# A change to a kernel

A Trainium2 kernel in raw Bass. Each change is traced through the code before it is run; then its result is given, and at the end why.

## The inputs

From the reference program:

~~~python
D_MODEL = 1024
BATCH = 1
SEQ = 128
DEPTH = 1
DEC_BATCH = 1
DEC_SEQ = 1024
PAST_LEN = 128
GRID_W = 64
GLA_HEADS = 4
GLA_KEY = D_MODEL // 2
GLA_VAL = D_MODEL
GLA_DK = GLA_KEY // GLA_HEADS
GLA_DV = GLA_VAL // GLA_HEADS
GATE_RANK = 16
GLA_TAU = 16.0
GLA_CHUNK = 64
S5_WIDTH = D_MODEL
S5_GROUP = 16
S5_GROUPS = S5_WIDTH // S5_GROUP
S5_STATE = 64
S5_CHUNK = 128
LRU_WIDTH = 3 * D_MODEL // 2
LRU_BLOCK = 128
LRU_BLOCKS = LRU_WIDTH // LRU_BLOCK
LRU_CONV = 4
LRU_C = 8.0
MLP_HIDDEN = 4 * D_MODEL
ALPHA = (2.0 * DEPTH) ** 0.25
BETA = (8.0 * DEPTH) ** -0.25
IN_WIDTHS = (GLA_KEY, GLA_KEY, GLA_VAL, GLA_VAL, 2 * GATE_RANK, S5_WIDTH, LRU_WIDTH, LRU_WIDTH, 3 * D_MODEL)
IN_COLS = sum(IN_WIDTHS)
kernel_name = "hybrid_gla_s5_rglru_flow_step"
F32 = jnp.float32
~~~

The reference program's inputs, by name, type and shape:

~~~text
x_prompt: float32 [1, 128, 1024]
x_sample: float32 [1, 1024, 1024]
state_gla: float32 [1, 1, 2, 4, 128, 256]
state_s5_re: float32 [1, 1, 2, 64, 64]
state_s5_im: float32 [1, 1, 2, 64, 64]
state_lru: float32 [1, 1, 2, 1536]
c: float32 [1, 1024]
c_ctx: float32 [1024]
w_ada: float32 [1, 1024, 6144]
b_ada: float32 [1, 6144]
w_in: float32 [1, 1024, 10272]
gla_w_gate: float32 [1, 2, 16, 512]
gla_b_gate: float32 [1, 2, 512]
gla_norm_g: float32 [1, 1024]
s5_lam_re: float32 [1, 2, 64, 64]
s5_lam_im: float32 [1, 2, 64, 64]
s5_log_step: float32 [1, 2, 64]
s5_b_re: float32 [1, 64, 64, 16]
s5_b_im: float32 [1, 64, 64, 16]
s5_c_re: float32 [1, 64, 16, 64]
s5_c_im: float32 [1, 64, 16, 64]
s5_d: float32 [1, 1024]
s5_w_glu: float32 [1, 1024, 1024]
lru_conv_w: float32 [1, 4, 1536]
lru_conv_b: float32 [1, 1536]
lru_w_a: float32 [1, 2, 12, 128, 128]
lru_b_a: float32 [1, 2, 1536]
lru_w_i: float32 [1, 2, 12, 128, 128]
lru_b_i: float32 [1, 2, 1536]
lru_lam: float32 [1, 2, 1536]
w_br_gla: float32 [1, 1024, 1024]
w_br_s5: float32 [1, 1024, 1024]
w_br_lru: float32 [1, 1536, 1024]
w_out: float32 [1, 1024, 1024]
ln1_g: float32 [1, 1024]
ln1_b: float32 [1, 1024]
ln2_g: float32 [1, 1024]
ln2_b: float32 [1, 1024]
w_mlp_in: float32 [1, 1024, 4096]
w_mlp_out: float32 [1, 4096, 1024]
~~~

## The kernel

This version passes the check below. Parts that the changes do not touch are left out, as marked.

~~~python
from contextlib import ExitStack
import numpy as np
import concourse.bass as bass
from concourse import mybir
F32 = mybir.dt.float32
F32R = mybir.dt.float32r
I32 = mybir.dt.int32
ALU = mybir.AluOpType
ACT = mybir.ActivationFunctionType
P = 128
D = 1024
KD = D // P
TC = 128
TS = 1024
T = TC + TS
NB = 3
BW = T // NB
# ... lines 18 to 21 left out
HEADS = 4
DK = 128
# ... lines 24 to 28 left out
LBLK = 12
CONV = 4
LRU_C = 8.0
NMOD1 = 2 * KD
# ... lines 33 to 35 left out
LXS = TC + 5
XCW = LXW - CONV + 1
XCS = LXS - LXC
GROUPS = 64
S5P = 64
S5I = 16
SCH = 8
NCH = T // SCH
# ... lines 44 to 46 left out
HG = 4
NHG = HID // P // HG
UW = 1024
# ... lines 50 to 60 left out
    def __init__(self, eng, sem, i=0, per=0):
        self.eng, self.sem, self.base, self.per, self.n = eng, sem, i * per, per, 0
    def mark(self, ins):
        ins.then_inc(self.sem, 1)
        self.n += 1
# ... lines 66 to 80 left out
class Early:
    COLS = 4 * T + HEADS * DK + 4 * HEADS + NPAIR + T // 2 + 2 * UW
    def __init__(self, nc, ctx):
        def sb(name, shape, dt=F32):
            return ctx.enter_context(nc.sbuf_tensor(name, shape, dt))
        self.glr, self.q = sb("glr", [P, T]), sb("q", [P, T])
        self.wgate = sb("wgate", [P, HEADS, DK])
        self.params = sb("gla_params", [P, HEADS, 4])
        self.qd, self.ki = sb("qd0", [P, T]), sb("ki0", [P, T])
# ... lines 90 to 95 stand in the diff
        self.zero = ctx.enter_context(nc.sbuf_tensor("zero", [P, 1], F32))[:, 0:1]
        self.psum = ctx.enter_context(nc.psum_tensor("bank", [P, 8 * 512], F32))
        self.bank = [self.psum[:, i * 512:(i + 1) * 512] for i in range(8)]
        self.stage, self.sems = 1, []
    def weight_buffers(self, ctx):
        self.raw, self.hi, self.lo = ([ctx.enter_context(self.nc.sbuf_tensor(f"w{self.stage}_{part}{s}", [P, UW], dt)) for s in range(2)]
                                      for part, dt in (("raw", F32), ("hi", F32R), ("lo", F32R)))
    def sem(self, name):
        self.sems.append(self.nc.alloc_semaphore(name=f"stage{self.stage}_{name}"))
        return self.sems[-1]
    def end_stage(self):
        self.nc.clear_and_free_semaphores(self.sems)
        self.nc.all_engine_barrier()
        self.stage, self.sems = self.stage + 1, []
def low_parts(pool, lo, raw, hi):
    for x in range(0, UW, UW // 4):
        part = slice(x, x + UW // 4)
        ins = pool.tensor_tensor(lo[:, part], raw[:, part], hi[:, part].bitcast(F32), ALU.subtract)
    return ins
class Stream:
    def __init__(self, core, name):
        self.core = core
        self.raw, self.hi, self.lo = [r[:] for r in core.raw], core.hi, core.lo
        self.raw_in = [core.sem(f"{name}_raw_in{s}") for s in range(2)]
        self.hi_done = core.sem(f"{name}_hi_done")
        self.split_done = core.sem(f"{name}_split_done")
        self.proj_done = core.sem(f"{name}_proj_done")
        self.bank_free = [core.sem(f"{name}_bank_free{s}") for s in range(2)]
# ... lines 124 to 128 left out
    def load(self, sync, u, par, src, width=UW):
        sync.wait_ge(self.split_done, u + 1)
        sync.dma_start(self.raw[par][:, 0:width], src).then_inc(self.raw_in[par], 16)
    def split(self, pool, u, par, q, groups_before, width=UW, used=None):
        pool.wait_ge(self.raw_in[par], 16 * q + 16)
        if used is None:
            pool.wait_ge(self.proj_done, groups_before + PROJ0)
        else:
            pool.wait_ge(used[0], used[1])
        w = slice(0, width)
        pool.tensor_tensor(self.hi[par][:, w], self.raw[par][:, w], self.core.zero.to_broadcast([P, width]),
                           ALU.add).then_inc(self.hi_done, 1)
        pool.wait_ge(self.hi_done, u + 1)
        pool.tensor_tensor(self.lo[par][:, w], self.raw[par][:, w], self.hi[par][:, w].bitcast(F32),
                           ALU.subtract).then_inc(self.split_done, 1)
# ... lines 144 to 151 left out
    def project(self, pe, u, par, q, rhi, rlo, set_=None, nk=KD, k0=0, wait_split=True, start=True, stop=True,
                free=None):
# ... lines 154 to 168 left out
def modulate_and_lru(core, hhi, hlo, mod, lctx, gctx):
    nc, dram = core.nc, core.dram
    with ExitStack() as ctx:
        ctx.callback(core.end_stage)
        def sb(name, shape, dt=F32):
            return ctx.enter_context(nc.sbuf_tensor(name, shape, dt))
        def sem(name):
            return core.sem(name)
        NSR, NSC = 4, 5
        S = Stream(core, "lru")
        with ExitStack() as early:
            def tmp_sb(name, shape):
                return early.enter_context(nc.sbuf_tensor(name, shape, F32))
# ... lines 182 to 184 left out
            crow = tmp_sb("crow", [P, 2, D])
# ... lines 186 to 190 left out
        s5_lam = lctx.enter_context(nc.sbuf_tensor("lam", [P, 3, GROUPS], F32))
# ... lines 192 to 198 left out
        it = [sb(f"it{d}", [P, T]) for d in range(2)]
# ... lines 200 to 210 left out
        bada = sb("bada", [P, NMOD1])
# ... lines 212 to 225 left out
        cvec_in, small_in, crow_in, silu_done, row_used, col_used, pos_done, h_done, hi_done, lo_done = (
            sem(n) for n in ("cvec_in", "small_in", "crow_in", "silu_done", "row_used", "col_used", "pos_done", "h_done", "hi_done",
                             "lo_done"))
# ... lines 229 to 254 left out
                def load_row(m):
                    if m >= NSR:
                        sync.wait_ge(row_used, 2 * (m - NSR + 1))
                    sync.dma_start(wrow[m % NSR][:], dram["w_ada_rows"][m]).then_inc(wrow_in[m % NSR], 16)
# ... lines 259 to 678 left out
def gla(core, hhi, hlo, pre, lam):
    nc, dram = core.nc, core.dram
    with ExitStack() as ctx:
        ctx.callback(core.end_stage)
        def sb(name, shape, dt=F32):
            return ctx.enter_context(nc.sbuf_tensor(name, shape, dt))
        def sem(name):
            return core.sem(name)
        S = Stream(core, "gla")
# ... lines 688 to 721 left out
        y_out = [sem(f"y_out{b}") for b in range(NB)]
# ... lines 723 to 726 left out
        LAST = HEADS - 1
# ... lines 728 to 733 left out
        SLOT = [0, 1, 0, 2, 1]
# ... lines 735 to 807 left out
        def last_use(u):
            kind, h, w = UNITS[u]
            if kind == "v":
                key = ("value", h, 0, NPAIR - 1)
                return AT_STEP[key], item_mm, ITEM[key] + 1
            n = FIRST_BAND[UNITS[u]] + NB - 1
            return AT_STEP[n] if n >= PRE_BANDS else BEFORE, band_mm, n + 1
        USED = {u: last_use(max(x for x in range(u) if SLOT[x] == SLOT[u])) for u in range(5, len(SLOT))}
        USED[4] = (BEFORE, band_mm, FIRST_BAND["q", 0, 0] + NB)
# ... lines 817 to 837 left out
        with nc.Block() as block:
# ... lines 839 to 850 left out
                def load(u):
                    src = dram["gla_units"][u] if u < len(UNITS) else dram["s5_units"][u - len(UNITS)]
                    S.load(sync, u, u % 2, src)
# ... lines 854 to 1124 left out
            def _(dve):
# ... lines 1126 to 1296 left out
                normalise(LAST, 2)
                resonate(LAST, 4)
                resonate(LAST, 5)
G4 = 4
# ... lines 1301 to 1307 stand in the diff
        def sb(name, shape, dt=F32):
            return ctx.enter_context(nc.sbuf_tensor(name, shape, dt))
        def sem(name):
            return core.sem(name)
        H1, H2 = slice(0, S5P), slice(S5P, P)
        UNITS_U, UNITS_G = KD, 3 * KD
        UNITS = UNITS_U + UNITS_G
        BANDS_U = NB * UNITS_U
        LEAD = 8
        HELD = 2
        LAST = NBT
        RESET = (NCC, NCS)
        S = Stream(core, "s5")
        S.raw, S.hi, S.lo = S.raw[::-1], S.hi[::-1], S.lo[::-1]
# ... lines 1322 to 1328 left out
        fins = sb("s5_fins", [P, 2, GROUPS])
# ... lines 1330 to 1333 left out
        with ExitStack() as early:
            def tmp_sb(name, shape):
                return early.enter_context(nc.sbuf_tensor(name, shape, F32))
# ... lines 1337 to 1373 left out
        yb = [sb(f"yb{s}", [P, G4, NCH]) for s in range(2)]
        kst = [sb(f"kst{s}", [32, G4, KW]) for s in range(2)]
# ... lines 1376 to 1394 stand in the diff
            return bank[:, :, 0:2 * NCH].rearrange("p b (g c) -> p b g c", c=NCH)
# ... lines 1396 to 1419 left out
        with nc.Block() as block:
            @block.sync
            def _(sync):
# ... lines 1423 to 1485 left out
                for n in range(LAST + 1):
                    for u in units_from(n):
                        load_unit(u)
                    if n + 1 < NBT:
# ... lines 1490 to 1492 left out
                        if n >= 1:
                            sync.wait_ge(rot_done, n)
                        load_tab(n + 1)
                    if n < NBT:
                        sync.wait_ge(item_free, K_ITEM[n] + 1)
                        kd = dram["kd"][n * G4:(n + 1) * G4].rearrange("g j d i -> j g (d i)")
                        ks = kst[n % 2]
                        sync.dma_start(kd[:, :, SCH * S5I:(2 * SCH - 1) * S5I],
# ... lines 1501 to 1507 stand in the diff
                            dst = dram["y_d"][m * G4 * S5I:(m + 1) * G4 * S5I].rearrange("(g i) t c -> i g t c", i=S5I)[:, :, t, :]
                            sync.dma_start(dst, yb[m % 2][t * S5I:(t + 1) * S5I]).then_inc(y_out[m % 2], 16)
                    if n < NBT:
                        sync.wait_ge(kd_out, 32 * n + 32)
                        if n >= 2:
                            sync.wait_ge(item_done, Y_ITEM[n - 2] + 1 + 1)
# ... lines 1514 to 1524 stand in the diff
                st = Chain(pool, pool_s)
                def input_weights(n):
                    gs = slice(n * G4, (n + 1) * G4)
# ... lines 1528 to 1554 left out
                for n in range(LAST + 1):
# ... lines 1556 to 1559 left out
                    if n + 2 < NBT:
# ... lines 1561 to 1566 stand in the diff
                    u, b = divmod(n, NB)
                    par = u % 2
                    if b == 0:
                        pe.wait_ge(S.split_done, u + 3)
# ... lines 1571 to 1573 left out
                    cols = slice(b * BW, (b + 1) * BW)
# ... lines 1575 to 1579 left out
                    mm.then_inc(band_done, 1)
# ... lines 1581 to 1665 left out
            def _(act):
# ... lines 1667 to 1776 left out
                for n in range(LAST + 1):
                    for b in bands(n, 0):
                        evac_gate(b)
                    if n + 1 < NBT:
                        evac_t(n + 1)
                    for b in bands(n, 1):
# ... lines 1783 to 1788 stand in the diff
                            b_blocks(n + 1)
                    for b in bands(n, 2):
                        evac_gate(b)
                    if n + 1 < NBT:
                        decay(n + 1)
                    if n:
# ... lines 1795 to 1800 stand in the diff
                TT, TS_, STT = dve.tensor_tensor, dve.tensor_scalar, dve.scalar_tensor_tensor
                M, A_, SB = ALU.mult, ALU.add, ALU.subtract
                re, im = lam[:, 0, :], lam[:, 1, :]
# ... lines 1804 to 1964 left out
                def states(n):
# ... lines 1966 to 1985 left out
                    dve.sem_inc(scan_done, 1)
# ... lines 1987 to 1997 left out
                    dve.sem_inc(rot_done, 1)
                for n in range(NBT):
                    if n == 1:
# ... lines 2001 to 2024 stand in the diff
        crow, wrow = scr[:, 0:2 * D], scr[:, 2 * D:3 * D]
        junk = core.psum[:, 6 * 512:8 * 512]
        NLATE = 6 * KD - NMOD1
        dot, bada = sb("mrg_dot", [P, NLATE, 2]), sb("mrg_bada", [P, NLATE])
        crow_in, crow_silu, row_in, row_used, bada_in = (
            sem(n) for n in ("crow_in", "crow_silu", "row_in", "row_used", "bada_in"))
# ... lines 2031 to 2035 left out
        gt = [sb(f"gt{s}", [P, T]) for s in range(2)]
        (used, filled, hi_f, glu_done, dve_s, merged_done) = (
            sem(n) for n in ("used", "filled", "hi_f", "glu_done", "dve_s", "merged_done"))
        yin_in = [sem(f"yin_in{s}") for s in range(4)]
        y_out = [sem(f"y_out{s}") for s in range(2)]
        gt_in = [sem(f"gt_in{s}") for s in range(2)]
# ... lines 2042 to 2053 left out
        (ln_in, const_done, vis_mm, act_free, dve_free, mixed, pos_added, xs_done, mean_mm, cent_done, sq_done, qs_done, var_mm,
         rs_done, xh_done, t_done, h_hi, lo_done, xa_done, ahi_done, alo_done, out_done, sum_s, y_stored) = (
            sem(n) for n in ("ln_in", "const_done", "vis_mm", "act_free", "dve_free", "mixed", "pos_added", "xs_done", "mean_mm",
                             "cent_done", "sq_done", "qs_done", "var_mm", "rs_done", "xh_done", "t_done", "h_hi", "lo_done",
# ... lines 2058 to 2063 stand in the diff
        U0 = UNIT[OUT]
        OUT_UNITS = [(4, 0), (5, 1), (0, 2), (1, 3), (2, 4), (3, 5), (6, 0), (7, 1), (4, 0), (5, 1), (6, 0), (7, 1)]
        M0 = U0 + len(OUT_UNITS)
        UG = 2 * HG
        END = M0 + UG * NHG
        SLOT = {U0 + n: slot for n, (_, slot) in enumerate(OUT_UNITS)}
# ... lines 2070 to 2075 left out
        for b, order in enumerate(OUT_ORDER):
# ... lines 2077 to 2102 left out
        for u in range(M0 - 4, END):
            before = [w for w in range(U0, u) if SLOT[w] == SLOT[u]]
# ... lines 2105 to 2110 left out
        def source(u):
            if u < M0:
                return dram["w_out"][OUT_UNITS[u - U0][0]]
            return dram["mlp_units"][u - M0]
        def band_cols(b):
            return slice(b * BW, (b + 1) * BW)
# ... lines 2117 to 2159 stand in the diff
                lo, hi = (x.rearrange("p (c t) -> p c t", t=SCH) for x in (lo, hi))
            dve.tensor_tensor(lo, src, hi, ALU.subtract).then_inc(filled, 1)
        with nc.Block() as block:
            @block.sync
# ... lines 2164 to 2172 stand in the diff
                def lru_units(m):
# ... lines 2174 to 2205 stand in the diff
                    sync.wait_ge(filled, FILL[OUT] + m + 1)
                    sync.dma_start(x1[:, m, :], dram["x_t"][m]).then_inc(x_in[m], 16)
                load(U0)
                load(U0 + 1)
# ... lines 2210 to 2229 left out
                def store_y(b, k0, k1):
                    sync.dma_start(dram["y"].rearrange("k p t -> p k t")[:, k0:k1, band_cols(b)],
                                   x1[:, k0:k1, band_cols(b)]).then_inc(y_stored, 16)
# ... lines 2233 to 2240 left out
                sync.wait_ge(last_done, 2)
                store_y(NB - 1, KD - 2, KD)
# ... lines 2243 to 2263 stand in the diff
                for u in range(U0, END):
                    pool.wait_ge(S.hi_done, u + 1)
                    pool.tensor_tensor(WLO[SLOT[u]], S.raw[u % 2], WHI[SLOT[u]].bitcast(F32),
                                       ALU.subtract).then_inc(S.split_done, 1)
                for n in range(TAIL, len(VISITS)):
# ... lines 2269 to 2273 left out
                    if m == 1:
                        ins = pool.tensor_tensor(xs, x1[:, 0, band_cols(b)], xk, ALU.add)
                    elif m:
                        pool.wait_ge(tail_sum, (KD - 2) * b + m - 1)
                        ins = pool.tensor_tensor(xs, xs, xk, ALU.add)
                    if m:
                        ins.then_inc(tail_sum, 1)
            @block.tensor
            def _(pe):
# ... lines 2283 to 2372 left out
                mean(2 * NB - 1, NB - 1)
# ... lines 2374 to 2399 stand in the diff
                    for b in range(NB):
# ... lines 2401 to 2419 stand in the diff
                        act.wait_ge(used, USED0 + USED[OUT] - (8 if u == U0 else 0))
                    else:
                        before = [w for w in range(U0, u) if SLOT[w] == SLOT[u]]
                        done = LAST_USE[before[-1]] if before else AT["in", NHG - 1, HG - 1, NB - 1]
                        act.wait_ge(vis_mm, done + 1)
                    act.activation(WHI[SLOT[u]], S.raw[u % 2], ACT.Copy).then_inc(S.hi_done, 1)
# ... lines 2426 to 2468 left out
                def high(b, ks):
                    for k in ks:
# ... lines 2471 to 2474 left out
                        ins.then_inc(t_done, 1)
                    for k in ks:
                        act.wait_ge(t_done, KD * b + k + 1)
                        act.activation(yhi[:, k, band_cols(b)], sq[:, k, :], ACT.Copy).then_inc(h_hi, 1)
# ... lines 2479 to 2486 left out
                for m in range(KD):
                    if m == KD - 1:
                        unit_hi(U0)
                        unit_hi(U0 + 1)
# ... lines 2491 to 2497 stand in the diff
                unit_hi(U0 + 3)
# ... lines 2499 to 2544 left out
                    final(NB - 1, k)
# ... lines 2546 to 2568 stand in the diff
                    dve.wait_ge(row_in, 16 * a + 16)
                    for c in range(2):
                        dve.scalar_tensor_tensor(junk, wrow, 1.0, crow[:, c * D:(c + 1) * D], ALU.mult, ALU.mult,
                                                 accum_out=dot[:, a, c:c + 1]).then_inc(row_used, 1)
                        dve.wait_ge(row_used, 2 * a + c + 1)
                def modulation():
                    dve.wait_ge(bada_in, 16)
                    st(dve.tensor_tensor(mod[:, NMOD1:6 * KD, :], dot[:], bada[:].unsqueeze(2).to_broadcast([P, NLATE, 2]), ALU.add))
                    st(dve.tensor_scalar(mod[:, 4 * KD:5 * KD, :], mod[:, 4 * KD:5 * KD, :], 1.0, None, ALU.add))
                def norm_vectors():
# ... lines 2579 to 2583 left out
                    st(dve.tensor_tensor(bmod, bmod, mod[:, 3 * KD:4 * KD, :], ALU.add))
                    dve.sem_inc(ln_made, 1)
                def gated(ph, m):
# ... lines 2587 to 2593 stand in the diff
                        if ph == LRU:
                            ins = dve.tensor_tensor(dst, bk, g, ALU.mult)
                            ins.then_inc(S.bank_free[par], 1)
                        else:
                            st(dve.tensor_tensor(g, bk, g, ALU.mult))
                            dve.tensor_tensor(dst, dst, g, ALU.add).then_inc(S.bank_free[par], 1)
                    dve.wait_ge(S.bank_free[par], 3 * (4 * ph + m // 2) + 6)
# ... lines 2601 to 2631 stand in the diff
                def add_grid(n):
# ... lines 2633 to 2762 left out
                for k in range(KD - 2, KD):
                    dve.wait_ge(xh_done, KD * (2 * NB - 1) + k + 1)
                    xk = x1[:, k, band_cols(NB - 1)]
                    dve.tensor_scalar(xk, xk, lnp[:, 2, k:k + 1], lnp[:, 3, k:k + 1], ALU.mult, ALU.add).then_inc(last_done, 1)
def build(nc, dram):
# ... lines 2768 to 2773 stand in the diff
            core.weight_buffers(hctx)
            with ExitStack() as lctx:
# ... lines 2776 to 2785 stand in the diff
def tables():
    quarter = D // 4
# ... lines 2788 to 2796 left out
def layout(a):
    f = {n: np.asarray(v) for n, v in a.items()}
    cols = np.cumsum((0, 512, 512, 1024, 1024, 32, 1024, 1536, 1536, 3072))
    w_in = f["w_in"][0]
    part = [w_in[:, cols[n]:cols[n + 1]] for n in range(9)]
    q, k, v, r, glr, u, lx, ly, gates = part
# ... lines 2803 to 2845 left out
    for i in range(S5I):
        skip[:, i, :, i] = f["s5_d"][0].reshape(GROUPS * S5I // P, P // S5I, S5I)[:, :, i].T
# ... lines 2848 to 2857 stand in the diff
        return np.ascontiguousarray(vec.reshape(KD, P).T)
# ... lines 2859 to 2874 left out
    arrays, dram = {}, {}
    for name, a in layout(inputs).items():
        arrays[f"in_{name}"] = a
        dram[name] = nc.dram_tensor(f"in_{name}", a.shape, mybir.dt.from_np(a.dtype), kind="ExternalInput").ap()
    for name, shape in SCRATCH.items():
        dram[name] = nc.dram_tensor(f"mid_{name}", shape, F32, kind="Internal").ap()
    for name, shape in OUTPUTS.items():
        dram[name] = nc.dram_tensor(f"out_{name}", shape, F32, kind="ExternalOutput").ap()
# ... lines 2883 to 2889 left out
~~~

## The check

Each version is built for the chip and then run in the instruction-level simulator with its race detector on. The run must end, and the outputs must be finite and agree with the reference within bounds. A version can fail by a data race, a semaphore race, a deadlock, NaN or inf, wrong values, a read of memory that it has not written, or a refusal by the build. The simulator fills memory that was never written with NaN and refuses most reads of bytes that still belong to an earlier tile.

## Change 1, to the kernel above

~~~diff
--- before.py
+++ after.py
@@ -90,6 +90,26 @@
         self.mids = sb("mids0", [P, NPAIR])
         self.run = sb("run", [P, T], mybir.dt.bfloat16)
         self.hi, self.lo = sb("gla_hi", [P, UW], F32R), sb("gla_lo", [P, UW], F32R)
+class Merge:
+    LEAD = 2
+    def __init__(self, nc, ctx):
+        def sb(name, shape, dt=F32):
+            return ctx.enter_context(nc.sbuf_tensor(name, shape, dt))
+        self.nc = nc
+        self.x1 = sb("x1", [P, KD, T])
+        self.raw, self.hi, self.lo = ([sb(f"mw_{part}{s}", [P, UW], dt) for s in range(2)]
+                                      for part, dt in (("raw", F32), ("hi", F32R), ("lo", F32R)))
+        self.y = sb("mrg_y", [P, LBLK, 2, T], F32R)
+        self.cols = KD * T + 6 * UW + 2 * LBLK * T
+        self.yb = None
+    def alloc_sems(self):
+        def sem(name):
+            return self.nc.alloc_semaphore(name=f"lead_{name}")
+        self.y_out = [sem(f"y_out{s}") for s in range(2)]
+        self.y_in = [sem(f"y_in{k}") for k in range(KD)]
+        self.w_in = [sem(f"w_in{s}") for s in range(2)]
+        self.w_hi, self.w_lo, self.y_hi, self.y_lo = (sem(n) for n in ("w_hi", "w_lo", "y_hi", "y_lo"))
+        self.sems = self.y_out + self.y_in + self.w_in + [self.w_hi, self.w_lo, self.y_hi, self.y_lo]
 class Core:
     def __init__(self, nc, ctx, dram):
         self.nc, self.ctx, self.dram = nc, ctx, dram
@@ -1301,7 +1321,7 @@
 NBT = GROUPS // G4
 LAGS = SCH + 1
 KW = SCH * S5I
-def s5_and_gates(core, hhi, hlo, lam):
+def s5_and_gates(core, hhi, hlo, lam, merge):
     nc, dram = core.nc, core.dram
     with ExitStack() as ctx:
         ctx.callback(core.end_stage)
@@ -1376,19 +1396,22 @@
         v = sb("s5v", [P, 2, G4, NCH])
         (p_in, act_p, trig, dve_s, pw_done, pq_done, bb_done, lag_mm, lag_done, lag_out, tab_done, tab_in0, tab_in1,
          band_done, band_free, item_done, item_free, w_done, w_free, wt_done, ca_done, pool_s, coef_done, bblk_done,
-         scan_done, rot_done, fin_s, hn_done, kd_out, y_out0, y_out1, fin_out, const_done) = (
+         scan_done, rot_done, fin_s, hn_done, kd_out, fin_out, const_done) = (
             sem(n) for n in (
                 "p_in", "act_p", "trig", "dve_s", "pw_done", "pq_done", "bb_done", "lag_mm", "lag_done", "lag_out",
                 "tab_done", "tab_in0", "tab_in1", "band_done", "band_free", "item_done", "item_free", "w_done", "w_free",
                 "wt_done", "ca_done", "pool_s", "coef_done", "bblk_done", "scan_done", "rot_done", "fin_s", "hn_done",
-                "kd_out", "y_out0", "y_out1", "fin_out", "const_done"))
+                "kd_out", "fin_out", "const_done"))
         blk_clear = sem("blk_clear")
         tab_out = [sem(f"tab_out{s}") for s in range(2)]
         ub_in = [sem(f"ub_in{s}") for s in range(3)]
         wia_in = [sem(f"wia_in{s}") for s in range(2)]
         u_st = [sem(f"u_st{s}") for s in range(2)]
         gate_out = [sem(f"s5_gate_out{s}") for s in range(2)]
-        tab_in, y_out = [tab_in0, tab_in1], [y_out0, y_out1]
+        tab_in = [tab_in0, tab_in1]
+        merge.alloc_sems()
+        y_out, merge.yb = merge.y_out, yb[(NBT - 1) % 2]
+        GATED = 3 + BANDS_U + NB * UNITS_G
         bank_r = core.psum[:, 4 * 512:6 * 512].rearrange("p (b x) -> p b x", b=2)
         bank_i = core.psum[:, 6 * 512:8 * 512].rearrange("p (b x) -> p b x", b=2)
         def w_view(bank):
@@ -1501,7 +1524,17 @@
                                        ks[0:S5I, :, 0:(SCH - 1) * S5I]).then_inc(kd_out, 16)
                         sync.dma_start(kd[:, :, 0:(SCH - 1) * S5I],
                                        ks[S5I:2 * S5I, :, S5I:SCH * S5I]).then_inc(kd_out, 16)
-                    if n:
+                    if n == LAST:
+                        sync.wait_ge(band_done, GATED)
+                        def lead_tile(k):
+                            sync.dma_start(merge.x1[:, k, :], dram["y_lru"][k + 1]).then_inc(merge.y_in[k], 16)
+                        sync.dma_start(merge.raw[0][:], dram["w_br_lru"][0][:, 0:UW]).then_inc(merge.w_in[0], 16)
+                        for k in range(3):
+                            lead_tile(k)
+                        sync.dma_start(merge.raw[1][:, 0:4 * P], dram["w_br_lru"][0][:, UW:UW + 4 * P]).then_inc(merge.w_in[1], 16)
+                        for k in range(3, KD):
+                            lead_tile(k)
+                    elif n:
                         sync.wait_ge(item_free, Y_ITEM[n - 1] + 1 + 1)
                         m = n - 1
                         for t in range(SCH):
@@ -1514,11 +1547,8 @@
                         for s in range(SCH):
                             d0 = (SCH - 1 - s) * S5I
                             sync.dma_start(wias[n % 2][s * S5I:(s + 1) * S5I], kd[:, :, d0:d0 + P]).then_inc(wia_in[n % 2], 16)
-                sync.wait_ge(fin_s, 2 * NBT)
-                sync.dma_start(dram["new_s5"], fins[:]).then_inc(fin_out, 16)
                 sync.wait_ge(fin_out, 16)
                 for s in range(2):
-                    sync.wait_ge(y_out[s], 128 * (NBT // 2))
                     sync.wait_ge(gate_out[s], 16 * (UNITS_G // 2))
             @block.gpsimd
             def _(pool):
@@ -1561,6 +1591,11 @@
                         input_weights(n + 2)
                     splits(bands(n, 2))
                     splits(bands(n, 3))
+                pool.wait_ge(merge.w_hi, 1)
+                low_parts(pool, merge.lo[0], merge.raw[0], merge.hi[0]).then_inc(merge.w_lo, 1)
+                pool.wait_ge(merge.w_hi, 2)
+                pool.tensor_tensor(merge.lo[1][:, 0:4 * P], merge.raw[1][:, 0:4 * P], merge.hi[1][:, 0:4 * P].bitcast(F32),
+                                   ALU.subtract).then_inc(merge.w_lo, 1)
             @block.tensor
             def _(pe):
                 def band(n):
@@ -1783,6 +1818,13 @@
                         evac_gate(b)
                     if n:
                         resets(n - 1)
+                    if n == LAST:
+                        act.wait_ge(fin_s, 2 * NBT)
+                        act.dma_start(dram["new_s5"], fins[:]).then_inc(fin_out, 16)
+                        act.wait_ge(merge.w_in[0], 16)
+                        act.activation(merge.hi[0][:], merge.raw[0][:], ACT.Copy).then_inc(merge.w_hi, 1)
+                        act.wait_ge(merge.y_in[0], 16)
+                        act.activation(merge.y[:, 0, 0, :], merge.x1[:, 0, :], ACT.Copy).then_inc(merge.y_hi, 1)
                     if n < NBT:
                         evac_k(n)
                         if n + 1 < NBT:
@@ -1795,6 +1837,11 @@
                         evac_y(n - 1)
                     for b in bands(n, 3):
                         evac_gate(b)
+                for k in range(1, Merge.LEAD):
+                    act.wait_ge(merge.y_in[k], 16)
+                    act.activation(merge.y[:, k, 0, :], merge.x1[:, k, :], ACT.Copy).then_inc(merge.y_hi, 1)
+                act.wait_ge(merge.w_in[1], 16)
+                act.activation(merge.hi[1][:, 0:4 * P], merge.raw[1][:, 0:4 * P], ACT.Copy).then_inc(merge.w_hi, 1)
             @block.vector
             def _(dve):
                 st = Chain(dve, dve_s)
@@ -2001,24 +2048,29 @@
                         dve.wait_ge(const_done, 1)
                     output_weights(n)
                     states(n)
-def merge_and_mlp(core, mod, x1):
+                for k in range(Merge.LEAD):
+                    dve.wait_ge(merge.y_hi, k + 1)
+                    dve.tensor_tensor(merge.y[:, k, 1, :], merge.x1[:, k, :], merge.y[:, k, 0, :].bitcast(F32),
+                                      ALU.subtract).then_inc(merge.y_lo, 1)
+def merge_and_mlp(core, mod, merge):
     nc, dram = core.nc, core.dram
     with ExitStack() as ctx:
         ctx.callback(core.end_stage)
+        core.sems += merge.sems
         def sb(name, shape, dt=F32):
             return ctx.enter_context(nc.sbuf_tensor(name, shape, dt))
         def sem(name):
             return core.sem(name)
         USED0 = 9
-        GLU, LRU, GLA_, S5_, OUT = range(5)
-        ORDER = [list(range(8)), [8, 9, 10, 11, 0, 1, 2, 3, 4, 5, 6, 7], [8, 9, 10, 11, 0, 1, 2, 3],
-                 [4, 5, 6, 7, 8, 9, 10, 11], list(range(8))]
-        USED = [0, 64, 160, 224, 288]
-        FILL = [0, 8, 20, 28, 36]
-        UNIT = [0, 8, 24, 32, 40]
+        LRU, GLU, GLA_, S5_, OUT = range(5)
+        ORDER = [list(range(12)), list(range(8)), [8, 9, 10, 11, 0, 1, 2, 3], [4, 5, 6, 7, 8, 9, 10, 11], list(range(8))]
+        USED = [0, 96, 160, 224, 288]
+        FILL = [0, 12, 20, 28, 36]
+        UNIT = [0, 16, 24, 32, 40]
+        x1 = merge.x1
+        core.raw, core.hi, core.lo = merge.raw, merge.hi, merge.lo
         S = Stream(core, "mrg")
-        yhi = sb("yhi", [P, LBLK, T], F32R)
-        ylo = sb("ylo", [P, LBLK, T], F32R)
+        yhi, ylo = merge.y[:, :, 0, :], merge.y[:, :, 1, :]
         yin_mem = sb("yin", [P, 4 * T])
         yin = [yin_mem[:, s * T:(s + 1) * T] for s in range(4)]
         scr = sb("mrg_scr", [P, 3 * D])
@@ -2058,6 +2110,8 @@
                              "xa_done", "ahi_done", "alo_done", "out_done", "sum_s", "y_stored"))
         sd_s, ln_made, tail_sum, last_done = sem("sd_s"), sem("ln_made"), sem("tail_sum"), sem("last_done")
         x_in = [sem(f"x_in{m}") for m in range(KD)]
+        GATED = {LRU: 0, GLA_: 1, S5_: 2}
+        WEIGHTS = {GLU: "w_glu", GLA_: "w_br_gla", S5_: "w_br_s5"}
         WHI = [S.hi[0][:], S.hi[1][:]] + [yhi[:, n, 0:UW] for n in (8, 9, 10, 11, 0, 1)]
         WLO = [S.lo[0][:], S.lo[1][:]] + [ylo[:, n, 0:UW] for n in (8, 9, 10, 11, 0, 1)]
         OUT_ORDER = [[4, 5, 0, 1, 2, 3, 6, 7], [6, 7, 0, 1, 2, 3, 4, 5], [4, 5, 0, 1, 6, 7, 2, 3]]
@@ -2117,43 +2171,48 @@
         def parts(b):
             return [(0, 0, TC), (1, TC, BW)] if b == 0 else [(1, b * BW, (b + 1) * BW)]
         loads = []
-        for ph, name, off in ((LRU, "y_lru", 1), (GLA_, "y_gla", 2), (S5_, "y_s5", 0)):
+        for ph, name, off in ((LRU, "y_lru", 1), (GLU, "y_d", 0), (GLA_, "y_gla", 2), (S5_, "y_s5", 0)):
             for k, slot in enumerate(ORDER[ph]):
-                tile = slot if ph == LRU else k
-                loads.append((name, tile + off, slot))
+                loads.append((name, k + off, slot))
         def last_use(ph, slot):
             k = len(ORDER[ph])
             return USED0 + USED[ph] + 7 * k + ORDER[ph].index(slot) + 1
-        free_at = ([None] * 4 + [last_use(GLU, s) for s in range(8)] + [last_use(LRU, s) for s in (8, 9, 10, 11, 0, 1, 2, 3)]
-                   + [last_use(LRU, s) for s in (4, 5, 6, 7)] + [last_use(GLA_, s) for s in (8, 9, 10, 11)])
+        free_at = ([None] * 12 + [last_use(LRU, s) for s in range(8)] + [last_use(LRU, s) for s in (8, 9, 10, 11)]
+                   + [last_use(GLU, s) for s in range(8)] + [last_use(GLA_, s) for s in (8, 9, 10, 11)])
+        def ring(f):
+            return f % 4, 16 * (f // 4 - 1)
         def turned(tile):
             return tile[:].rearrange("p (t c) -> p c t", t=SCH)
-        def issue(act, n):
-            if n < len(loads):
-                name, tile, _ = loads[n]
-                act.dma_start(yin[n % 4][:], dram[name][tile]).then_inc(yin_in[n % 4], 16)
-        def fill_act(act, n, src=None, slot=None, f=None):
+        def issue(act, f):
+            if f < len(loads):
+                name, tile, _ = loads[f]
+                src = dram[name][tile] if name != "y_d" else dram[name][tile * P:(tile + 1) * P].rearrange("p t c -> p (t c)")
+                if name == "y_s5":
+                    act.wait_ge(y_out[tile % 2], 16 * (tile // 2 + 1))
+                act.dma_start(yin[f % 4][:], src).then_inc(yin_in[f % 4], 16)
+        def raw_tile(f):
+            if f < KD:
+                return x1[:, f, :]
+            return turned(yin[f % 4]) if loads[f][0] == "y_d" else yin[f % 4][:]
+        def fill_act(act, f, src=None, slot=None):
             if src is None:
-                _, _, slot = loads[n]
-                f = n + 8
-                if 1 <= n < 4:
-                    act.wait_ge(filled, f)
-                    issue(act, n + 3)
-                elif n >= 6:
+                src, slot = raw_tile(f), loads[f][2]
+                if f >= 14:
                     act.wait_ge(filled, f - 1)
-                    issue(act, n + 2)
-                act.wait_ge(yin_in[n % 4], 16 * (KD // 4 + n // 4 + 1))
-                if free_at[n] is not None:
-                    act.wait_ge(used, free_at[n])
-                src = yin[n % 4][:]
+                    issue(act, f + 2)
+                if f < KD:
+                    act.wait_ge(merge.y_in[f], 16)
+                else:
+                    act.wait_ge(yin_in[f % 4], ring(f)[1])
+                if free_at[f] is not None:
+                    act.wait_ge(used, free_at[f])
             dst = yhi[:, slot, :]
             if len(src.shape) == 3:
                 dst = dst.rearrange("p (c t) -> p c t", t=SCH)
             act.activation(dst, src, ACT.Copy).then_inc(hi_f, 1)
-        def fill_dve(dve, n, src=None, slot=None, f=None):
+        def fill_dve(dve, f, src=None, slot=None):
             if src is None:
-                _, _, slot = loads[n]
-                f, src = n + 8, yin[n % 4][:]
+                src, slot = raw_tile(f), loads[f][2]
             dve.wait_ge(hi_f, f + 1)
             lo, hi = ylo[:, slot, :], yhi[:, slot, :].bitcast(F32)
             if len(src.shape) == 3:
@@ -2164,9 +2223,9 @@
             def _(sync):
                 S.prime(sync)
                 sync.sem_inc(used, USED0)
-                with sync.Fori(0, 4) as i:
-                    for j in range(2):
-                        S.load(sync, 2 * i + j, j, dram["w_glu"][bass.ds(2 * i + j, 1)].rearrange("a p n -> (a p) n"))
+                sync.sem_inc(S.split_done, 2)
+                sync.sem_inc(S.raw_in[0], 16)
+                sync.sem_inc(S.raw_in[1], 16)
                 def tile_of(src, idx, q, par):
                     sync.wait_ge(S.bank_free[par], 3 * q + 3)
                     sync.dma_start(gt[par][:], dram[src][bass.ds(idx, 1)].rearrange("a p n -> (a p) n")).then_inc(gt_in[par], 16)
@@ -2174,32 +2233,59 @@
                     w = dram["w_br_lru"][bass.ds(m, 1)].rearrange("a p n -> (a p) n")
                     S.load(sync, UNIT[LRU] + 2 * m, 0, w[:, 0:UW])
                     S.load(sync, UNIT[LRU] + 2 * m + 1, 1, w[:, UW:UW + 4 * P], 4 * P)
+                def tile_unit(ph, m, par):
+                    S.load(sync, UNIT[ph] + m, par, dram[WEIGHTS[ph]][bass.ds(m, 1)].rearrange("a p n -> (a p) n"))
                 def load_row(a, used_rows):
                     if used_rows is not None:
                         sync.wait_ge(row_used, used_rows)
                     sync.dma_start(wrow, dram["w_ada_rows"][bass.ds(NROW + a, 1)].rearrange("a p n -> (a p) n")).then_inc(row_in, 16)
-                lru_units(0)
+                for f in range(KD, LBLK):
+                    sync.dma_start(yin[f % 4][:], dram["y_lru"][f + 1]).then_inc(yin_in[f % 4], 16)
                 lru_units(1)
+                tile_of("gates", 2 * KD, 0, 0)
+                tile_of("gates", 2 * KD + 1, 0, 1)
+                last = NBT - 1
+                for t in range(SCH):
+                    dst = dram["y_d"][last * G4 * S5I:(last + 1) * G4 * S5I].rearrange("(g i) t c -> i g t c", i=S5I)[:, :, t, :]
+                    sync.dma_start(dst, merge.yb[t * S5I:(t + 1) * S5I]).then_inc(merge.y_out[last % 2], 16)
+                sync.dma_start(crow, dram["crow"].rearrange("c d -> (c d)").partition_broadcast(P)).then_inc(crow_in, 16)
+                sync.dma_start(bada[:], dram["bada"][:, NMOD1:6 * KD]).then_inc(bada_in, 16)
+                for m in range(2, 4):
+                    lru_units(m)
+                    tile_of("gates", 2 * KD + m, m // 2, m % 2)
+                load_row(0, None)
+                lru_units(4)
+                tile_of("gates", 2 * KD + 4, 2, 0)
+                for m in range(5, KD):
+                    lru_units(m)
+                    tile_of("gates", 2 * KD + m, m // 2, m % 2)
+                    for a in (2 * m - 9, 2 * m - 8):
+                        load_row(a, 2 * a)
+                for m in range(2):
+                    tile_unit(GLU, m, m)
+                load_row(7, 14)
+                for m in range(2, KD):
+                    tile_unit(GLU, m, m % 2)
+                    load_row(6 + m, 12 + 2 * m)
+                for m in range(2):
+                    tile_unit(GLA_, m, m)
+                    load_row(14 + m, 28 + 2 * m)
                 for s in range(2):
                     sync.wait_ge(y_out[s], 16 * (KD // 2))
-                tile_of("gates", 2 * KD, 4, 0)
-                load_row(0, None)
-                tile_of("gates", 2 * KD + 1, 4, 1)
-                load_row(1, 2)
-                load_row(2, 4)
+                for m in range(2):
+                    tile_of("gates", m, 4 * GLA_, m)
+                load_row(16, 32)
+                load_row(17, 34)
                 with sync.Fori(1, 4) as i:
                     for j in range(2):
-                        lru_units(2 * i + j)
-                        tile_of("gates", 2 * KD + 2 * i + j, 4 + i, j)
-                        for x in range(2):
-                            load_row(4 * i + 2 * j + x - 1, 8 * i + 4 * j + 2 * x - 2)
-                load_row(2 * KD - 1, 4 * KD - 2)
-                for ph, w, src, t0, a0 in ((GLA_, "w_br_gla", "gates", 0, 2 * KD), (S5_, "w_br_s5", "gates", KD, 3 * KD)):
-                    with sync.Fori(0, 4) as i:
-                        for j in range(2):
-                            S.load(sync, UNIT[ph] + 2 * i + j, j, dram[w][bass.ds(2 * i + j, 1)].rearrange("a p n -> (a p) n"))
-                            tile_of(src, t0 + 2 * i + j, 4 * ph + i, j)
-                            load_row(a0 + 2 * i + j, 2 * a0 + 4 * i + 2 * j)
+                        tile_unit(GLA_, 2 * i + j, j)
+                        tile_of("gates", 2 * i + j, 4 * GLA_ + i, j)
+                        load_row(2 * KD + 2 * i + j, 4 * KD + 4 * i + 2 * j)
+                with sync.Fori(0, 4) as i:
+                    for j in range(2):
+                        tile_unit(S5_, 2 * i + j, j)
+                        tile_of("gates", KD + 2 * i + j, 4 * S5_ + i, j)
+                        load_row(3 * KD + 2 * i + j, 6 * KD + 4 * i + 2 * j)
                 def load(u):
                     S.load(sync, u, u % 2, source(u))
                 def load_x(m):
@@ -2243,21 +2329,17 @@
                 sync.wait_ge(y_stored, 32 * NB + 16)
             @block.gpsimd
             def _(pool):
+                pool.sem_inc(S.hi_done, 2)
                 pool.memset(eps[:], LN_EPS).then_inc(const_done, 1)
                 def split(u, par, q, used_at, width=UW):
                     S.split(pool, u, par, q, None, width, (used, used_at + USED0))
-                with pool.Fori(0, 4) as i:
-                    for j in range(2):
-                        split(2 * i + j, j, i, 16 * i + 8 * j - 8)
-                with pool.Fori(0, 4) as i:
-                    for j in range(2):
-                        before = USED[LRU] + 24 * i + 12 * j
-                        split(UNIT[LRU] + 4 * i + 2 * j, 0, 4 + 2 * i + j, before - 4)
-                        split(UNIT[LRU] + 4 * i + 2 * j + 1, 1, 4 + 2 * i + j, before, 4 * P)
-                for ph in (GLA_, S5_):
+                for m in range(1, KD):
+                    split(UNIT[LRU] + 2 * m, 0, m, 12 * m - 4)
+                    split(UNIT[LRU] + 2 * m + 1, 1, m, 12 * m, 4 * P)
+                for ph in (GLU, GLA_, S5_):
                     with pool.Fori(0, 4) as i:
                         for j in range(2):
-                            extra = 4 if ph == GLA_ and j == 0 else 0
+                            extra = 4 if ph == GLU and j == 0 else 0
                             split(UNIT[ph] + 2 * i + j, j, UNIT[ph] // 2 + i, USED[ph] + 16 * i + 8 * j - 8 + extra)
                 pool.wait_ge(row_used, 2 * NLATE)
                 pool.memset(ones, 1.0 / D).then_inc(const_done, 1)
@@ -2374,26 +2456,21 @@
                 variance(2 * NB - 1)
             @block.scalar
             def _(act):
-                def issue_s5(k):
-                    act.dma_start(yin[k % 4][:], dram["y_d"][k * P:(k + 1) * P].rearrange("p t c -> p (t c)")).then_inc(yin_in[k % 4], 16)
-                for k in range(4):
-                    issue_s5(k)
-                act.dma_start(crow, dram["crow"].rearrange("c d -> (c d)").partition_broadcast(P)).then_inc(crow_in, 16)
-                act.dma_start(bada[:], dram["bada"][:, NMOD1:6 * KD]).then_inc(bada_in, 16)
-                for k in range(KD):
-                    if k >= 2 and k + 2 < KD:
-                        act.wait_ge(filled, k - 1)
-                        issue_s5(k + 2)
-                    act.wait_ge(yin_in[k % 4], 16 * (k // 4 + 1))
-                    fill_act(act, None, turned(yin[k % 4]), k, k)
+                act.sem_inc(hi_f, Merge.LEAD)
+                for f in range(Merge.LEAD, LBLK):
+                    fill_act(act, f)
+                for s in range(2):
+                    act.wait_ge(merge.y_out[s], 128 * (NBT // 2))
+                for f in range(12, 16):
+                    act.wait_ge(filled, f - 3)
+                    issue(act, f)
                 act.wait_ge(crow_in, 16)
                 act.activation(crow, crow, ACT.Silu).then_inc(crow_silu, 1)
-                for n in range(4):
-                    act.wait_ge(filled, n + 5)
-                    issue(act, n)
+                for f in range(12, 20):
+                    fill_act(act, f)
                 for m in range(KD):
                     if m < 2:
-                        act.wait_ge(filled, KD)
+                        act.wait_ge(S.bank_free[m], 3 + 12 * GLU)
                     else:
                         act.wait_ge(y_out[m % 2], 16 * (m // 2))
                     act.wait_ge(used, USED0 + USED[GLU] + 8 * (m + 1))
@@ -2401,19 +2478,14 @@
                         act.activation(gt[m % 2][:, b * BW:(b + 1) * BW], core.bank[3 * (m % 2) + b][:, 0:BW],
                                        ACT.Sigmoid).then_inc(S.bank_free[m % 2], 1)
                     if m < 4:
-                        fill_act(act, m)
-                    if m == 4:
-                        act.wait_ge(filled, KD + 4)
-                        issue(act, 7)
+                        fill_act(act, 20 + m)
                     if m == KD - 1:
-                        for n in range(4, 9):
-                            fill_act(act, n)
+                        for f in range(24, 28):
+                            fill_act(act, f)
                     act.wait_ge(glu_done, m + 1)
                     act.dma_start(dram["y_s5"][m], gt[m % 2][:]).then_inc(y_out[m % 2], 16)
-                for n in range(9, 12):
-                    fill_act(act, n)
-                for n in range(12, 28):
-                    fill_act(act, n)
+                for f in range(28, 36):
+                    fill_act(act, f)
                 def unit_hi(u):
                     act.wait_ge(S.raw_in[u % 2], 16 * (u // 2) + 16)
                     if u < U0 + 6:
@@ -2491,7 +2563,7 @@
                     act.wait_ge(merged_done, m + 1)
                     if m >= 4:
                         act.wait_ge(used, last_use(S5_, m))
-                    fill_act(act, None, x1[:, m, :], m, FILL[OUT] + m)
+                    fill_act(act, FILL[OUT] + m, x1[:, m, :], m)
                 act.wait_ge(const_done, 2)
                 act.wait_ge(filled, FILL[OUT])
                 unit_hi(U0 + 2)
@@ -2546,23 +2618,9 @@
             @block.vector
             def _(dve):
                 st = Chain(dve, dve_s)
-                for k in range(KD):
-                    dve.wait_ge(yin_in[k % 4], 16 * (k // 4 + 1))
-                    fill_dve(dve, None, turned(yin[k % 4]), k, k)
-                for m in range(KD):
-                    if m == KD - 1:
-                        for n in range(4, 8):
-                            fill_dve(dve, n)
-                    dve.wait_ge(S.bank_free[m % 2], 3 * (m // 2) + 6)
-                    gm = gt[m % 2][:]
-                    tmp = x1[:, m % 2, :]
-                    st(dve.tensor_tensor(tmp, yhi[:, m, :].bitcast(F32), ylo[:, m, :].bitcast(F32), ALU.add))
-                    dve.tensor_tensor(gm, gm, tmp, ALU.mult).then_inc(glu_done, 1)
-                    dve.wait_ge(glu_done, m + 1)
-                    if m < 4:
-                        fill_dve(dve, m)
-                for n in range(8, 12):
-                    fill_dve(dve, n)
+                dve.sem_inc(filled, Merge.LEAD)
+                for f in range(Merge.LEAD, LBLK):
+                    fill_dve(dve, f)
                 def dots(a):
                     if a == 0:
                         dve.wait_ge(crow_silu, 1)
@@ -2587,7 +2645,7 @@
                     k = len(ORDER[ph])
                     par = m % 2
                     dve.wait_ge(used, USED0 + USED[ph] + k * (m + 1))
-                    dve.wait_ge(gt_in[par], 16 * (4 * (ph - 1) + m // 2 + 1))
+                    dve.wait_ge(gt_in[par], 16 * (4 * GATED[ph] + m // 2 + 1))
                     for b in range(NB):
                         cols = slice(b * BW, (b + 1) * BW)
                         bk, dst, g = core.bank[3 * par + b][:, 0:BW], x1[:, m, cols], gt[par][:, cols]
@@ -2601,31 +2659,48 @@
                     if ph == S5_:
                         dve.sem_inc(merged_done, 1)
                 for m in range(KD):
-                    dots(2 * m)
-                    dots(2 * m + 1)
+                    if m >= 4:
+                        dots(2 * m - 8)
+                        dots(2 * m - 7)
                     if m == KD - 1:
-                        for n in range(12, 20):
-                            fill_dve(dve, n)
+                        for f in range(12, 20):
+                            fill_dve(dve, f)
                     gated(LRU, m)
+                for m in range(KD):
+                    dots(KD + m)
+                    if m == KD - 1:
+                        for f in range(24, 28):
+                            fill_dve(dve, f)
+                    dve.wait_ge(S.bank_free[m % 2], 12 * GLU + 3 * (m // 2) + 6)
+                    for b in range(NB):
+                        gm, tmp = gt[m % 2][:, band_cols(b)], core.bank[6 + b % 2][:, 0:BW]
+                        st(dve.tensor_tensor(tmp, yhi[:, m, band_cols(b)].bitcast(F32), ylo[:, m, band_cols(b)].bitcast(F32), ALU.add))
+                        ins = dve.tensor_tensor(gm, gm, tmp, ALU.mult)
+                        if b < NB - 1:
+                            st.mark(ins)
+                    ins.then_inc(glu_done, 1)
+                    dve.wait_ge(glu_done, m + 1)
+                    if m < 4:
+                        fill_dve(dve, 20 + m)
+                for f in range(28, 32):
+                    fill_dve(dve, f)
                 for m in range(KD):
                     dots(2 * KD + m)
                     if m == KD - 1:
-                        for n in range(24, 28):
-                            fill_dve(dve, n)
+                        for f in range(32, 36):
+                            fill_dve(dve, f)
                     gated(GLA_, m)
-                    if m < 4:
-                        fill_dve(dve, 20 + m)
                 for m in range(KD):
                     dots(3 * KD + m)
                     if m == KD - 1:
                         modulation()
                     gated(S5_, m)
                     if m < 4:
-                        fill_dve(dve, None, x1[:, m, :], m, FILL[OUT] + m)
+                        fill_dve(dve, FILL[OUT] + m, x1[:, m, :], m)
                     if m == KD - 2:
                         for n in range(4, KD - 1):
-                            fill_dve(dve, None, x1[:, n, :], n, FILL[OUT] + n)
-                fill_dve(dve, None, x1[:, KD - 1, :], KD - 1, FILL[OUT] + KD - 1)
+                            fill_dve(dve, FILL[OUT] + n, x1[:, n, :], n)
+                fill_dve(dve, FILL[OUT] + KD - 1, x1[:, KD - 1, :], KD - 1)
                 norm_vectors()
                 dve.wait_ge(pos_in, 32)
                 su = Chain(dve, sum_s)
@@ -2768,6 +2843,8 @@
     with ExitStack() as ctx:
         core = Core(nc, ctx, dram)
         mod = ctx.enter_context(nc.sbuf_tensor("mod", [P, 6 * KD, 2], F32))
+        with ExitStack() as over:
+            merge = Merge(nc, over)
         with ExitStack() as hctx:
             hhi = hctx.enter_context(nc.sbuf_tensor("hhi", [P, KD, T], F32R))
             hlo = hctx.enter_context(nc.sbuf_tensor("hlo", [P, KD, T], F32R))
@@ -2776,10 +2853,9 @@
                 with ExitStack() as gctx:
                     pre, lam = modulate_and_lru(core, hhi, hlo, mod, lctx, gctx)
                     gla(core, hhi, hlo, pre, lam)
-                s5_and_gates(core, hhi, hlo, lam)
-        x1 = ctx.enter_context(nc.sbuf_tensor("x1", [P, KD, T], F32))
-        core.weight_buffers(ctx)
-        merge_and_mlp(core, mod, x1)
+                s5_and_gates(core, hhi, hlo, lam, merge)
+        ctx.enter_context(nc.sbuf_tensor("merge_hold", [P, merge.cols], F32))
+        merge_and_mlp(core, mod, merge)
 def units(w, tiles):
     k, m = w.shape
     return np.ascontiguousarray(w.reshape(k // P, P, m // P, P).transpose(2, 1, 0, 3)).reshape(m // P, P, k)[tiles]
@@ -2848,10 +2924,7 @@
     out["s5_skip"] = skip.reshape(P, GROUPS * S5I // P, S5I)
     st = np.stack([f["state_s5_re"][0, 0], f["state_s5_im"][0, 0]])
     out["s5_init"] = np.ascontiguousarray(st.transpose(1, 3, 0, 2)).reshape(P, 2, GROUPS)
-    order = [LBLK - HG + k for k in range(HG)] + list(range(LBLK - HG))
-    w = f["w_br_lru"][0].reshape(LBLK, P, D)[order].reshape(LBLK * P, D)
-    out["w_br_lru"] = units(w, slice(None))
-    for name in ("w_br_gla", "w_br_s5", "w_out"):
+    for name in ("w_br_lru", "w_br_gla", "w_br_s5", "w_out"):
         out[name] = units(f[name][0], slice(None))
     out["w_glu"] = units(f["s5_w_glu"][0], slice(None))
     def columns(vec):
~~~

### Trace

1. Inventory, in diff order.
- New `Merge`: `x1`, `mw_raw/hi/lo`, `mrg_y`, and `lead_*` semaphores.
- `s5_and_gates`: `y_out` moves to `merge`. The last `yb` store leaves the stage. At `n == LAST` sync loads LRU tiles and the first weights, and act, pool and dve split them. `new_s5` moves to act's queue.
- `merge_and_mlp`: LRU runs first and GLU second, with new `USED/FILL/UNIT`, `loads`, `free_at`, `ring`, sync order, pool splits, act fills and dve loops. GLU's temporary moves to PSUM banks 6 and 7.
- `build`: an overlay, then `merge_hold`. `layout`: `w_br_lru` in natural order.

2. Overlay addresses, in floats past `mod`. `x1` is 0..9216 and `hhi` is the same size. The six weight buffers fill 9216..15360, inside `hlo` (9216..18432). `mrg_y` slot k starts at 15360+2304k, so slot 0 ends at 17664 and slot 1 at 19968. Core weight buffers begin at 18432 in the order raw0, raw1, hi0.., so slot 1 covers raw0 and half of raw1. The total 9216+6144+27648 = 43008 equals `self.cols`, so `merge_hold` covers it.

3. Does lead work overwrite live `hhi`, `hlo` or core raw? Sync waits `band_done, GATED`, with GATED = 3+24+72 = 99, before any lead DMA. All 24+72 bands have then run on PE, which needed every raw split first. Act waits `merge.y_in[0]` and `merge.y_in[1]`, which descend from that wait. The 3 must be an initial increment; its line is left out.

4. Can act's new wait at `n == LAST` block the bands it needs? It waits `w_in[0]` before `bands(n, 3)` is evacuated. If PE's last bands need more free banks than remain, this closes a cycle. The contents of `bands` and the band bank count are left out, so this is not decided here.

5. Lead counts. `w_hi` reaches 1, then 2; pool waits both. `low_parts` increments on its last quarter. `y_hi` reaches 2 and dve waits k+1. In the next stage `hi_f`, `filled`, `hi_done` and `split_done` are advanced by 2, and `raw_in` by 16 each, for the same two tiles and units. `alloc_sems` takes the lead semaphores from `nc.alloc_semaphore`, not from `core.sem`, which keeps them out of the S5 clear; `core.sems += merge.sems` puts them into the merge stage's clear.

6. Weights. Unit 2 loads when `split_done >= 3`; with the two units of credit plus the two added it is 4, if `prime` supplies the usual 2 (left out). `split(UNIT[LRU]+2m, 0, m, 12m-4)`: m=1 waits `raw_in` 32 and used 8, the first eight tiles of m=0. m=7 waits 80. GLU begins at unit 16, q=8, `raw_in` 144, after eight LRU increments. With extra 4 it waits 92 = 84+8, when raw half 0 of LRU m=7 is done. These agree.

7. Tiles. f=2..7 read `x1` after `y_in[f]`. f=8..11 use ring value 16. f=12 is issued after `filled >= 9`, when dve has finished f=8 in the same slot. f=14 waits filled 13 and issues 16. The last issue is 35 at f=33. `free_at`: 12..19 wait LRU slots 0..7, 20..23 LRU slots 8..11, 24..31 GLU slots 0..7, 32..35 GLA slots 8..11. The last four match `ORDER[S5_]`.

8. GLU's dve also reads `yhi[:, m, :]`; do fills 24..27 overwrite slots 0..3 early? Act reaches them at m=7 after `glu_done >= 7`, so those reads ended. Slots 4..7 come after `glu_done >= 8`. Closed.

9. gt and banks. `gated(LRU, 0)` waits bank_free 6; sync's q=0 waits 3. Act GLU waits 15 = 3+12, after all LRU readers of that parity. GLA loads wait 27 plus `y_out` 64. `gt_in` uses GATED 0, 1, 2, matching four loads per phase and parity. Banks 6 and 7 belong to dve here: PE targets `3*par+b`, at most 5, and `junk` is also dve's. Each dve GLU operation reads at most one PSUM tensor, and `st` waits between the add and the multiply. Bank 6 is reused at b=2 after a marked multiply and the intervening `st`.

10. Row order: can sync and dve wait on each other? LRU m=4 needs rows 0 and 1; row 1 follows `tile_of` q=2 par 1, which needs only dve m=3. m=6 needs row 5, issued after `tile_of` for m=7, bank_free 12, dve m=5. m=7 needs row 7, behind GLU units 0 and 1, whose loads need split 15 at used 84, PE's LRU m=6, whose bank dve m=4 freed. GLU m=6 needs row 14 behind GLA unit 0, needing split 22 at used 96+44, PE GLU m=5. GLU m=7 needs row 15 behind split 23 at 96+48, also m=5. No cycle. Row-used values 14, 16, 28, 32, 34, 36, 48 each equal twice the row index.

11. `dots(0)` waits `crow_silu`, which act reaches after `merge.y_out` 1024 and filled 12. Sync issues the last eight stores before needing anything from dve, and dve fills 2..11 first. No deadlock. `y_d` loads follow both `merge.y_out` waits, so the DRAM read is ordered. `y_s5` loads wait their own store.

12. LRU order: `dram["y_lru"][k + 1]` goes to slot k, with natural weight blocks in UW+4·P halves. This is consistent with dropping the permutation. PE's phase code is left out and untouched; it must be indexed by phase.

13. `merge.yb` is read by DMA after its stage freed it, and the store of tile 14 from `yb[0]` is no longer waited for in S5. The full count of the semaphore of these stores is waited for only by act's `merge.y_out` waits in the merge stage. Before that, fills write `mrg_y` slots 2..11, and sync loads `yin`, `gt` and `crow`. The Trainium skill's DMA page states that DMAs on one queue are not ordered in completion. Any overlap of `yb` with those buffers might be a race. `yb` is allocated near the end of S5's tensors (only `kst` and two unseen lines lie between it and `v`), so it may sit above those buffers. The sizes before it are left out, and overlap cannot be shown.

14. Forecast. Printed counts agree across all phases and no cycle appears. The riskiest access is the late read of `merge.yb`, but its address is unseen. Next is act's wait at LAST. With no printed fault, passing is expected, with a data race the main alternative.

Verdict before the run: it passes the check (chance of passing: 64 in 100).

### Result

The version passed the check. It also gave the right result on a Trainium2 chip.

## Why change 1 passed

A near version failed with a semaphore race:

~~~text
SemaphoreRace: DVE (I-24602) waits for semaphore $115 stage4_hi_f >= 3, which can be met by Activation (I-23334) (incremented it to 1), Activation (I-23336) (incremented it to 2), SP (I-16023) (incremented it to 4) and also by Activation (I-23334) (incremented it to 1), Activation (I-23336) (incremented it to 2), Activation (I-23338) (incremented it to 5): on hardware the wait may pass after either.
~~~

From that version to this one:

~~~diff
--- before.py
+++ after.py
@@ -2225,9 +2225,6 @@
                 sync.sem_inc(used, USED0)
                 sync.sem_inc(S.split_done, 2)
-                sync.sem_inc(S.hi_done, 2)
                 sync.sem_inc(S.raw_in[0], 16)
                 sync.sem_inc(S.raw_in[1], 16)
-                sync.sem_inc(hi_f, Merge.LEAD)
-                sync.sem_inc(filled, Merge.LEAD)
                 def tile_of(src, idx, q, par):
                     sync.wait_ge(S.bank_free[par], 3 * q + 3)
@@ -2333,4 +2330,5 @@
             @block.gpsimd
             def _(pool):
+                pool.sem_inc(S.hi_done, 2)
                 pool.memset(eps[:], LN_EPS).then_inc(const_done, 1)
                 def split(u, par, q, used_at, width=UW):
@@ -2459,4 +2457,5 @@
             @block.scalar
             def _(act):
+                act.sem_inc(hi_f, Merge.LEAD)
                 for f in range(Merge.LEAD, LBLK):
                     fill_act(act, f)
@@ -2620,4 +2619,5 @@
             def _(dve):
                 st = Chain(dve, dve_s)
+                dve.sem_inc(filled, Merge.LEAD)
                 for f in range(Merge.LEAD, LBLK):
                     fill_dve(dve, f)
~~~

The place most easily broken is the credit for the two tiles the S5 stage already split. Dve's first wait in the merge stage is for f=2, `dve.wait_ge(hi_f, f + 1)`, so `hi_f >= 3`: two of credit plus one act fill.

In the near version `sync.sem_inc(hi_f, Merge.LEAD)` gave the credit while act's `fill_act` incremented the same semaphore, and nothing ordered SP against Activation. The message shows both ways to 3: two Activation increments plus SP (to 4), or three Activation increments without SP.

Here `act.sem_inc(hi_f, Merge.LEAD)` stands first on act, so every increment of `hi_f` up to that wait comes from one engine in program order, and only credit plus the first fill reaches 3. `dve.sem_inc(filled, Merge.LEAD)` does the same for `filled`, whose old form had the same shape (a report on it: not run).

SP's `split_done` credits are ordered before pool's increments: pool's first split waits `raw_in` 32, which needs SP's 16 and a load SP issues after all its credits.

The rule, from the message, is that a wait must not be meetable by different sets of unordered increments. In the near version 3 still required at least one act fill, so stale data is unlikely; on a chip: not run.

The trace in hindsight. The pass was forecast from counts. Step 5 came nearest: it recounted the credits, "are advanced by 2", but never asked which engine gives them, and that engine is all that separates the two versions.

Step 13 is false in "only `kst` and two unseen lines lie between it and `v`": `yb`, `kst` and `v` are consecutive lines, so zero are unseen. The other recounted numbers hold (43008, 99, 92, 140 and 144, 1024).

Steps 3 (the initial 3), 4, 6 (`prime`), 12 and 13 (addresses) rested on left-out lines. The result settles for this build that step 4's wait does not deadlock, that the late read of `merge.yb` is not reported as a race, and that PE's phase indexing gives right values.

To carry over. When work moved into an earlier stage is credited to a semaphore by `sem_inc`, check which engine gives the credit: it should be the engine that makes the later increments, or one ordered before them, unless every increment that a wait does not count is ordered after that wait or after the increments it counts, because a correct total alone does not rule out a semaphore race.
